# A change to a kernel

A Trainium2 kernel in raw Bass. Each change is traced through the code before it is run; then its result is given, and at the end why.

## The inputs

From the reference program:

~~~python
D_MODEL = 1024
BATCH = 1
SEQ = 256
DEPTH = 1
D_CONV = D_MODEL
CONV_WIDTH = 3
N_HEADS = 16
HEAD_DIM = 64
D_ATTN = N_HEADS * HEAD_DIM
ATTN_PATTERNS = ((128, 1), (512, 4), (2048, 16))
QB = 128
IN_COLS = 4 * D_CONV + 4 * D_ATTN + 2 * D_MODEL
EPS = 1e-6
DEPTH_2 = 2
N_MEM = 256
MAIN_W = 3 * D_MODEL // 4
N_HEADS_2 = MAIN_W // HEAD_DIM
MEM_HEADS = 4
MEM_W = D_MODEL - MAIN_W
MEM_HEAD_DIM = MEM_W // MEM_HEADS
MIX_W = MAIN_W + MEM_W
NSA_KV_HEADS = 1
NSA_KV_W = NSA_KV_HEADS * HEAD_DIM
CMP_LEN = 32
CMP_STRIDE = 16
CMP_HIDDEN = 4 * HEAD_DIM
SLC_BLOCK = 64
SLC_TOPK = 16
WINDOW = 512
NSA_Q_CHUNK = 64
FORCE_SCORE = 1.0e4
MOBA_BLOCK = 256
MOBA_TOPK = 3
MOBA_Q_CHUNK = 8
REL_BUCKETS = 32
REL_MAX_DIST = 128
D_FF = 2816
CONV_W = 3
N_A = DEPTH_2 // 2
N_B = DEPTH_2 - N_A
ALPHA = (2.0 * DEPTH_2) ** 0.25
BETA = (8.0 * DEPTH_2) ** -0.25
LN_EPS = 1e-5
NEG_INF = -1e30
TINY = 1e-30
A_IN = sum(A_IN_SIZES)
B_IN_SIZES = (MAIN_W, MEM_W)
B_IN = sum(B_IN_SIZES)
def setup_inputs(seed=0):
    out = dict(first_inputs(seed))
    for name, value in second_inputs(seed + 1).items():
        if name != "x":
            out[name + "_2"] = value
    return out
def setup_inputs(seed=0):
    import zlib
    import numpy as np
    out = dict(_drawn_inputs(seed))
    spreads = {}
    factors = {'norm_g': 3.77,
     'b_merge': 8.0,
     'final_g': 2.834,
     'a_cmp_pe_k_2': 8.0,
     'a_cmp_w1_k_2': 3.04,
     'a_cmp_w2_k_2': 3.168,
     'a_cmp_pe_v_2': 5.93,
     'a_w_mem_kv_2': 2.859,
     'b_w_mem_kv_2': 2.878,
     'ffn_conv_b_2': 8.0}
    for name, (base, spread) in spreads.items():
        noise = np.random.default_rng([zlib.crc32(name.encode()), seed]).standard_normal(out[name].shape)
        drawn = base * np.exp(spread * noise) if base else spread * noise
        out[name] = jnp.asarray(drawn.astype(out[name].dtype))
    for name, factor in factors.items():
        out[name] = (out[name] * factor).astype(out[name].dtype)
    return out
~~~

## The kernel

This version passes the check below. Parts that the changes do not touch are left out, as marked.

~~~python
from contextlib import ExitStack
import numpy as np
import concourse.bass as bass
from concourse import mybir
F32 = mybir.dt.float32
F32R = mybir.dt.float32r
BF16 = mybir.dt.bfloat16
ALU = mybir.AluOpType
ACT = mybir.ActivationFunctionType
AX = mybir.AxisListType
P = 128
T = 256
NT = T // P
D = 1024
# ... lines 15 to 17 left out
PAIRS2 = 6
NCMP = 15
# ... lines 20 to 27 left out
BIASW = 384
RELW = 512
CAUSAL = P + T
RING = 3
PER1 = 9
B_FIRST = KT
B_MIX = B_FIRST + PAIRS1 * PER1
B_KM0 = B_MIX + 3 * KT
B_NSA = B_KM0 + 2
# ... lines 37 to 47 left out
QUERY_BLOCK = (0, 1, 3, 5, 6, 7)
FILL_BLOCK = (2, 4, 8, 9)
PAIR_BANK = (5, 6, 4, 5, 6, 7, 6, 6, 6, 6)
FETCHED = {nm: (0, 1, 2, 3, 4, 5) if nm in ("n0", "n3") else (4, 5, 0, 1, 2, 3)
           for nm in ("n0", "n1", "n2", "n3", "n4")}
# ... lines 53 to 55 left out
WARM_PAIR = 6
WARM_SCORES = 4
def cmp_block(n):
    return B_CMP + n + n // 2
# ... lines 60 to 72 stand in the diff
    return before + 1
DEEP = 6
SLOT_SHIFT = 80
B_DEEP = B_KM0
def home_of(b):
    if b < B_DEEP:
        return b % RING
    m = (b - B_DEEP) % DEEP
    return RING + m if m < RING else (B_DEEP + m) % RING
def loads_of(b):
    if b < B_DEEP:
        return b // RING + 1
    earlier = len(range(home_of(b), B_DEEP, RING)) if home_of(b) < RING else 0
    return earlier + (b - B_DEEP) // DEEP + 1
def loads_per(b, blocks):
    return blocks // (RING if b < B_DEEP else DEEP)
class Chain:
    def __init__(self, engine, sem, per=0):
        self.engine, self.sem, self.per, self.n, self.i = engine, sem, per, 0, 0
    def begin(self, i):
        self.i, self.n = i, 0
    def link(self, instruction):
        self.n += 1
        instruction.then_inc(self.sem, 1)
        self.engine.wait_ge(self.sem, self.i * self.per + self.n if self.per else self.n)
    def end(self):
        assert self.n == self.per, self.n
def build_program(nc, a):
    ctx = ExitStack()
    with ctx:
        def sb(name, shape, dt=F32):
            return ctx.enter_context(nc.sbuf_tensor("sb_" + name, shape, dt))
# ... lines 105 to 107 left out
        bank = [two_banks[n // 2][:, n % 2 * 512:(n % 2 + 1) * 512] for n in range(4)]
# ... lines 109 to 111 left out
        raw = [sb(f"raw{n}", [P, KT, P]) for n in range(RING)]
        wh = [sb(f"wh{n}", [P, KT, P], F32R) for n in range(RING)]
        wl = [sb(f"wl{n}", [P, KT, P], F32R) for n in range(RING)]
        x_tok = sb("x_tok", [P, NT, D])
        z = sb("z", [P, NT, D])
# ... lines 117 to 123 stand in the diff
        flat = [sb(name, [P, 2 * KT * T + SLOT_SHIFT + 48], F32R) for name in ("mixh", "mixl")]
        mixh, mixl = [f[:, 0:2 * KT * T].rearrange("p (c k t) -> p c k t", c=2, k=KT) for f in flat]
        gates = sb("gates", [P, 2, KT, T])
# ... lines 127 to 134 left out
        bias = sb("bias", [P, 2, BIASW])
# ... lines 136 to 143 left out
        vm = sb("vm", [P, NT, T])
# ... lines 145 to 165 left out
        ident = sb("ident", [P, P])
        zeros = sb("zeros", [P, 512], BF16)
        relb = sb("relb", [33, 2 * PAIRS2])
# ... lines 169 to 174 stand in the diff
        relf = sc[0:2 * PAIRS2, 1, 0, :]
        hid_rows = sc[0:16, 1, 1, :]
        raw += [a4.rearrange("p a (b c) -> p (a b) c", c=P) for a4 in
                (gates[:, 0, 0:4, :], t_dg[:, :, :], gates[:, 0, 4:8, :])]
        for n in (2, 3, 0):
            place = slice(n * D + SLOT_SHIFT, (n + 1) * D + SLOT_SHIFT)
# ... lines 181 to 187 left out
        split_h, split_l, used = sem("split_h"), sem("split_l"), sem("used")
        gains_in, kv_free = sem("gains_in"), sem("kv_free")
        consts_in, ident_up, set_up = sem("consts_in"), sem("ident_up"), sem("set_up")
        dch, ach, pch = sem("dve_chain"), sem("act_chain"), sem("pool_chain")
# ... lines 192 to 197 left out
        S = {}
        norms = ["n0", "n1", "n2", "n3", "n4", "n5"]
        per_norm = {"sum": 2, "mean": 2, "var": 2, "rstd": 2, "z": 4, "x": 2, "half": 2, "off": 2,
                    "turned": KT, "xf": 6, "xf_act": 2, "xh": KT, "xl": KT}
        first_norm = {"sum": 1, "mean": 2, "x": 1, "half": 1, "off": 2}
# ... lines 203 to 209 left out
        def turned_x(nm, k):
            bk = bank[{"n0": (0, 1, 2, 3), "n3": (0, 1, 2, 4)}.get(nm, (4, 5, 6, 7))[k // 2]]
            return bk[:, (k % 2) * T:(k % 2 + 1) * T]
        def norm_wait(engine, nm, what, count):
            before = norms.index(nm) - first_norm.get(what, 0)
            engine.wait_ge(S[nm, what], before * per_norm[what] + count)
# ... lines 216 to 230 left out
            S["p3", what] = sem(f"p3_{what}")
# ... lines 232 to 235 left out
        def _(sp):
# ... lines 237 to 251 left out
            with sp.Fori(1, B_DEEP // RING) as i:
                for n in range(RING):
                    sp.wait_ge(split_l, i * RING + (n - RING + 1))
                    load(i * RING + n, n)
            for b in range(B_DEEP // RING * RING, B_DEEP):
                sp.wait_ge(split_l, b - RING + 1)
# ... lines 258 to 277 left out
            for n in range(2):
                cols = slice(n * 512, (n + 1) * 512)
                norm_wait(sp, "n5", "z", 3 + n)
                sp.dma_start(a["out"][0, P:2 * P, cols], x_tok[:, 1, cols]).then_inc(out_done, 16)
            sp.wait_ge(out_done, 16 * 3)
        @block.gpsimd
        def _(pool):
            chain = Chain(pool, pch)
            pool.memset(half[:, :], -0.5).then_inc(set_up, 1)
            chain.link(pool.memset(ident[:, :], 0.0))
            pool.affine_select(out=ident[:, :], in_=ident[:, :], compare_op=ALU.not_equal, fill=1.0,
# ... lines 289 to 291 left out
            pool.wait_ge(set_up, 6)
            def rstd(nm, t, eps):
                norm_wait(pool, nm, "var", t + 1)
                var, share = st[:, 6 + t:7 + t], 1.0 / D
# ... lines 296 to 303 stand in the diff
                    pool.dma_start(gb[:, 1, :], shift.partition_broadcast(P)).then_inc(gb_in, 16)
            def alibi(i):
                if not isinstance(i, int) or i:
                    pool.wait_ge(S["p1", "max"], i * 4)
                pool.dma_start(bias[:, :, 0:T], a["alibi"][bass.ds(i, 1)].rearrange(
                    "a p (h c) -> p (a h) c", h=2)).then_inc(S["p1", "bias_in"], 16)
            for t in range(NT):
                rstd("n0", t, EPS_RMS)
# ... lines 312 to 326 left out
            def relative(ph, i, per):
                if i > 0:
                    pool.wait_ge(S[ph, "max"], i * per)
                pool.dma_start(bias[:, :, :], skewed_rows(i)).then_inc(S[ph, "bias_in"], 16)
# ... lines 331 to 336 left out
            for i in range(PAIRS2):
# ... lines 338 to 348 left out
                for h in range(2):
                    for t in range(NT):
                        c = 8 + 2 * h + t
                        p = prc[i % 2][:, t, h, 0:NCMP]
                        pool.tensor_scalar(p, p, rg[:, c:c + 1], None, ALU.mult).then_inc(S["p3", "prob_pool"], 1)
# ... lines 354 to 369 left out
        def _(act):
            chain = Chain(act, ach)
            def make_high(b, more=0, slot=None):
                act.wait_ge(landed[home_of(b)], (loads_of(b) + more) * 16)
                act.activation(wh[slot_of(b) if slot is None else slot][:, :, :], raw[home_of(b)][:, :, :], ACT.Copy).then_inc(split_h, 1)
            def refill(i, b, per=RING):
                if isinstance(i, int):
                    i, b = 0, b + per * i
                    if b + RING >= N_BLOCKS:
                        return
                    act.wait_ge(used, used_before(b + RING))
                    make_high(b + RING)
                    return
                act.wait_ge(used, i * per + (b + 1))
                make_high(b + RING, i * loads_per(b + RING, per), slot_of(b + RING + per))
            def norm_var(nm, centred, soon=None):
                for t in range(1 if nm == "n4" else NT):
                    norm_wait(act, nm, "mean" if centred else "sum", t + 1)
                    if t:
                        norm_wait(act, nm, "var", t)
                    act.activation(sq[:, :], z[:, t, :], ACT.Square,
                                   bias=st[:, 4 + t:5 + t] if centred else 0.0,
                                   accum_out=st[:, 6 + t:7 + t]).then_inc(S[nm, "var"], 1)
                    if t == 0 and soon is not None:
                        refill(0, soon)
            def norm_high(nm, g, b):
                shift = [0.0 if b is None else gbt[:, b, k:k + 1] for k in range(KT)]
                for k in range(KT):
# ... lines 398 to 400 left out
                    act.activation(xh[:, k, :], turned_x(nm, k), ACT.Identity, scale=gbt[:, g, k:k + 1],
                                   bias=shift[k]).then_inc(S[nm, "xh"], 1)
                for k in (6, 7):
                    act.activation(xf[:, k, :], turned_x(nm, k), ACT.Identity, scale=gbt[:, g, k:k + 1],
                                   bias=shift[k]).then_inc(S[nm, "xf_act"], 1)
            def exps(ph, branch, h, causal=True, to=pr):
                for t in range(NT):
                    c = branch * 4 + h * 2 + t
                    cols = s384(t) if causal else slice(t * T, (t + 1) * T)
# ... lines 410 to 412 left out
            for t in range(NT):
                act.wait_ge(x_in[t], 16)
                act.activation(z[:, t, :], x_tok[:, t, :], ACT.Square,
                               accum_out=st[:, 6 + t:7 + t]).then_inc(S["n0", "var"], 1)
            act.wait_ge(gains_in, 16)
            def raw_high(k):
# ... lines 419 to 422 left out
                act.activation(xh[:, k, :], xf[:, k, :], ACT.Copy).then_inc(S["n0", "xh"], 1)
# ... lines 424 to 437 left out
            act.activation(t_d[:, :], bank[0][:, 0:T], ACT.Copy).then_inc(spread_s, 1)
            act.wait_ge(consts_in, 16 * 7)
            act.activation(bmh[:, :, :], bm[:, :, :], ACT.Copy, scale=0.5).then_inc(ach, 1)
            chain.n += 1
            act.wait_ge(ach, chain.n)
            def scaled_high(k):
                act.wait_ge(used, k + 1)
                act.wait_ge(p1_xm, k + 1)
                act.activation(xh[:, k, :], xf[:, k, :], ACT.Copy).then_inc(p1_xh, 1)
# ... lines 447 to 450 left out
            norm_wait(act, "n0", "rstd", 2)
# ... lines 452 to 454 left out
            def first(i):
                def made(p):
                    act.wait_ge(used, i * PER1 + (B_FIRST + p + 1))
# ... lines 458 to 464 left out
                act.activation(k_s[:, :], bank[1][:, 0:T], ACT.Copy).then_inc(S["p1", "free_act"], 1)
                again(1)
                made(2)
                act.activation(t_a[:, :], bank[2][:, 0:T], ACT.Copy).then_inc(S["p1", "free_act"], 1)
# ... lines 469 to 480 left out
                act.activation(t_c[:, :], bank[2][:, 0:T], ACT.Tanh, scale=0.5).then_inc(S["p1", "tz"], 1)
                again(5)
                made(6)
                act.activation(t_d[:, :], bank[0][:, 0:T], ACT.Tanh, scale=0.5).then_inc(S["p1", "ta"], 1)
# ... lines 485 to 489 left out
                act.activation(gates[:, 0, bass.ds(i, 1), :], bank[1][:, 0:T].unsqueeze(1), ACT.Tanh,
                               scale=0.5, bias=bmh[:, 0, bass.ds(i, 1)]).then_inc(S["p1", "free_act"], 1)
# ... lines 492 to 496 left out
                act.activation(gates[:, 1, bass.ds(i, 1), :], bank[2][:, 0:T].unsqueeze(1), ACT.Tanh,
                               scale=0.5, bias=bmh[:, 1, bass.ds(i, 1)]).then_inc(S["p1", "free_act"], 1)
# ... lines 499 to 502 left out
            def merge(i, buf=0):
                act.wait_ge(S["p2", "m"], i + 1)
                act.activation(mh[:, buf, :], t_c[:, :], ACT.Copy, scale=0.5).then_inc(S["p2", "mh"], 1)
            for j in range(KT // 2):
# ... lines 507 to 515 left out
                if j:
                    act.wait_ge(used, b + 5)
# ... lines 518 to 524 left out
                if j < 2:
                    part = slice(j * KT // 2, (j + 1) * KT // 2)
                    act.activation(memh[:, part, :], memf[:, part, :], ACT.Copy).then_inc(mem_h, 1)
# ... lines 528 to 530 left out
            def memory_keys(b):
                act.wait_ge(used, b + 2)
                for n in range(2):
                    act.activation(km[:, n, :], bank[2 + n][:, 0:T], ACT.Copy).then_inc(kv_free, 1)
# ... lines 535 to 539 left out
            def pt_evac(ph, want, dst, src):
                act.wait_ge(S[ph, "turned"], want)
                act.activation(dst, src, ACT.Copy).then_inc(S[ph, "pt_act"], 1)
# ... lines 543 to 568 left out
            act.wait_ge(used, b + 2)
            act.activation(ks2[0:DH, CMP:], bank[1][0:DH, 0:T], ACT.Copy).then_inc(S["p3", "free_act"], 1)
            act.activation(ks2[DH:P, CMP:], bank[1][0:DH, 0:T], ACT.Copy).then_inc(S["p3", "free_act"], 1)
            act.activation(kw2[0:DH, :], bank[1][DH:P, 0:T], ACT.Copy).then_inc(S["p3", "free_act"], 1)
            act.activation(kw2[DH:P, :], bank[1][DH:P, 0:T], ACT.Copy).then_inc(S["p3", "free_act"], 1)
            refill(0, b + 1)
            act.wait_ge(S["p3", "blk"], 1)
            act.activation(blkh[:, :, :, :], blk[:, :, :, :], ACT.Copy).then_inc(S["p3", "blkh"], 1)
            refill(0, b + 2)
            refill(0, b + 3)
            act.wait_ge(S["p3", "gate_in"], 1)
            act.activation(t_c[:, 72:144], t_c[:, 0:72], ACT.Tanh, scale=0.5).then_inc(S["p3", "free_act"], 1)
            def queries(i):
                n = QUERY_BLOCK[i]
# ... lines 583 to 592 stand in the diff
                    refill(0, pair_at(n))
# ... lines 594 to 600 stand in the diff
            for h in range(2):
                act.activation(vc[32 * h:32 * h + 16, :], bank[3][0:16, 192:256], ACT.Copy
                               ).then_inc(S["p3", "cmp"], 1)
            def branch_exps(i, br, heads=(0, 1)):
                for h in heads:
                    act.wait_ge(S["p3", "max"], i * 12 + (br * 4 + 2 * h + 2))
                    exps("p3", br, h, to=prs[i % 2])
            def compressed_exps(i):
# ... lines 609 to 611 left out
                for h in range(2):
                    for t in range(NT):
                        c = 8 + 2 * h + t
                        act.activation(prc[i % 2][:, t, h, 0:NCMP], scc[:, h, t, 0:NCMP], ACT.Exp,
                                       bias=mx[:, c:c + 1], scale=-1.0, accum_out=den[:, c:c + 1]
# ... lines 617 to 622 left out
            def nsa(i):
# ... lines 624 to 638 left out
                    memory_exps("pm3", 0)
                if i + 4 < PAIRS2:
                    queries(i + 4)
# ... lines 642 to 647 stand in the diff
            norm_var("n2", True, B_KM)
            refill(0, B_KM + 1)
            norm_high("n2", 2, 3)
            memory_keys(B_KM)
            def ffn(ph, layer, b0):
                def base(i, c):
                    act.activation(t_a[:, :], bank[2 * c][:, 0:T], ACT.Identity,
                                   bias=convf[:, layer, bass.ds(i, 1), 3], scale=convf[:, layer, bass.ds(i, 1), 2]
# ... lines 656 to 659 left out
                def high(i, c):
                    act.wait_ge(S[ph, "m"], i + 1)
                    act.activation(mh[:, c, :], t_c[:, :], ACT.Copy).then_inc(S[ph, "mh"], 1)
                def products(j):
# ... lines 664 to 668 left out
                    act.wait_ge(used, j * 6 + (b + 1))
# ... lines 670 to 675 left out
                    act.wait_ge(used, j * 6 + (b + 3))
# ... lines 677 to 683 left out
                    if not first:
                        act.wait_ge(used, j * 6 + (b + 5))
# ... lines 686 to 699 left out
            act.wait_ge(used, B_VM + 2)
# ... lines 701 to 703 left out
            act.wait_ge(used, B_QK)
            act.activation(v_both[:, 1, 0:512], bank[6][:, :], ACT.Copy).then_inc(v_up[1], 1)
            refill(0, B_QK - 1)
            def moba(i):
                b = B_QK + 2 * i
                act.wait_ge(used, b + 1)
                act.activation(q_s[:, :], bank[0][:, 0:T], ACT.Copy, scale=-0.125
                               ).then_inc(S["p5", "free_act"], 1)
                refill(0, b)
                act.wait_ge(used, b + 2)
                act.activation(k_s[:, :], bank[1][:, 0:T], ACT.Copy).then_inc(S["p5", "free_act"], 1)
# ... lines 715 to 725 left out
            for n in range(2):
                act.wait_ge(used, b + 1 + n)
                act.activation(qall[:, PAIRS2 + n, :], bank[n][:, 0:T], ACT.Copy, scale=-0.125
# ... lines 729 to 731 left out
            pt_evac("p5", 2 * PAIRS2 - 1, pt[:, 0, 0, 0:CAUSAL], bank[5][:, 0:CAUSAL])
            refill(0, b + 1)
            o_high("p5", PAIRS2 - 1, PAIRS2 - 1, 7)
# ... lines 735 to 740 stand in the diff
            for n in range(2):
                act.wait_ge(S["f1", "m"], FT - 1 + n)
                act.activation(two_banks[n][:, :], gb[:, n, :], ACT.Copy).then_inc(final_rows, 1)
            norm_var("n5", True)
        @block.vector
        def _(dve):
            chain = Chain(dve, dch)
            def make_low(b, more=0, slot=None):
                slot = slot_of(b) if slot is None else slot
# ... lines 750 to 752 left out
            def refill(i, b, per=RING):
                if isinstance(i, int):
                    i, b = 0, b + per * i
                    if b + RING >= N_BLOCKS:
                        return
                    make_low(b + RING)
                    return
                make_low(b + RING, i * per, slot_of(b + RING + per))
            def low(dst, src, high, s):
                dve.tensor_tensor(dst, src, high, ALU.subtract).then_inc(s, 1)
            def norm_x(nm, g, b, between={}):
                def fetch(k):
# ... lines 765 to 769 left out
                    if b is None:
                        dve.tensor_scalar(xf[:, k, :], ps, gbt[:, g, k:k + 1], None, ALU.mult
                                          ).then_inc(S[nm, "xf"], 1)
                    else:
                        dve.tensor_scalar(xf[:, k, :], ps, gbt[:, g, k:k + 1], gbt[:, b, k:k + 1],
                                          ALU.mult, ALU.add).then_inc(S[nm, "xf"], 1)
# ... lines 776 to 800 left out
            def norm_sum(nm, last_block, alpha, centred, x_from, fill=(), soon=None):
                fill = list(fill)
# ... lines 803 to 808 left out
                def mean(t, parts):
                    if parts == 1:
                        ins = dve.tensor_scalar(st[:, 4 + t:5 + t], st[:, t:t + 1], -1.0 / D, None, ALU.mult)
                    else:
                        ins = dve.tensor_scalar(st[:, 4 + t:5 + t], st[:, t:t + 1], st[:, 2:3], -1.0 / D,
                                                ALU.add, ALU.mult)
                    ins.then_inc(S[nm, "mean"], 1)
                def gained_last(t):
                    dve.wait_ge(final_rows, 1)
                    norm_wait(dve, nm, "mean", t + 1)
# ... lines 819 to 821 left out
                norm_wait(dve, nm, "half", 1)
                ins = add_up(0, slice(0, D), 0)
# ... lines 824 to 826 left out
                else:
                    ins.then_inc(S[nm, "sum"], 1)
                if nm == "n5":
                    gained_last(0)
                norm_wait(dve, nm, "half", 2)
                if nm == "n4":
                    for n in range(2):
                        cols = slice(n * D // 2, (n + 1) * D // 2)
                        if n:
                            dve.wait_ge(used, last_block + 1)
                        chain.link(dve.scalar_tensor_tensor(out=z[:, 1, cols], in0=x_tok[:, 1, cols], scalar=alpha,
                                                            in1=ysum[1][:, cols], op0=ALU.mult, op1=ALU.add))
                        chain.link(dve.bn_stats(pieces[:, 6 * n:6 * n + 6], z[:, 1, cols]))
                    norm_wait(dve, nm, "mean", 1)
                    dve.bn_aggr(moments[:, :], pieces[:, :]).then_inc(S[nm, "mean"], 1)
                    norm_wait(dve, nm, "mean", 2)
                    norm_wait(dve, nm, "var", 1)
                    dve.sem_inc(S[nm, "var"], 1)
                else:
                    chain.link(add_up(1, slice(0, D // 2), 2))
                    dve.wait_ge(used, last_block + 1)
                    ins = add_up(1, slice(D // 2, D), 1)
                if nm == "n4":
                    pass
                elif centred:
                    chain.link(ins)
                    mean(1, 2)
                else:
                    ins.then_inc(S[nm, "sum"], 1)
                if nm == "n5":
                    def shifted_last(t, cols):
                        norm_wait(dve, nm, "off", t + 1)
                        norm_wait(dve, nm, "rstd", t + 1)
                        dve.wait_ge(final_rows, 2)
                        return dve.scalar_tensor_tensor(out=x_tok[:, t, cols], in0=x_tok[:, t, cols],
                                                        scalar=st[:, 10 + t:11 + t], in1=two_banks[1][:, cols],
                                                        op0=ALU.mult, op1=ALU.add)
                    shifted_last(0, slice(0, D)).then_inc(S[nm, "z"], 2)
                    gained_last(1)
# ... lines 866 to 874 stand in the diff
                            dve.tensor_scalar(part, part, moments[:, 0:1], st[:, 10 + t:11 + t],
                                              ALU.subtract, ALU.mult).then_inc(S[nm, "z"], 1)
                        elif centred:
                            dve.tensor_scalar(part, part, st[:, 4 + t:5 + t], st[:, 10 + t:11 + t],
                                              ALU.add, ALU.mult).then_inc(S[nm, "z"], 1)
                        else:
                            dve.tensor_scalar(part, part, st[:, 10 + t:11 + t], None,
                                              ALU.mult).then_inc(S[nm, "z"], 1)
                    if t == 0 and soon is not None:
                        refill(0, soon)
                    if t == NT - 1:
                        for b in fill:
                            refill(0, b)
            def gained(nm, t):
                dve.wait_ge(gb_in, 16 + 32 * (norms.index(nm) - 1))
                return dve.tensor_tensor(x_tok[:, t, :], z[:, t, :], gb[:, 0, :], ALU.mult)
# ... lines 891 to 898 left out
            def score_min(ph, branch, h, src, guard, lead=0, turned=True):
                dve.sem_inc(seen, 1)
                for t in range(NT):
                    c = branch * 4 + h * 2 + t
                    keys = slice(P, T) if t == 0 else slice(0, T)
                    add = bias[:, h, keys]
                    if turned:
                        add = bias[:, h, BIASW - keys.stop:BIASW - keys.start][:, ::-1]
                    cols = slice(s384(t).start + lead * (t + 1), s384(t).stop + lead * (t + 1))
# ... lines 908 to 910 left out
            def scale_probs(ph, branch, h, factor, causal=True, p=pr):
                for t in range(NT):
                    c = branch * 4 + h * 2 + t
                    cols = s384(t) if causal else slice(t * T, (t + 1) * T)
                    dve.tensor_scalar(p[:, branch, h, cols], p[:, branch, h, cols],
                                      factor[:, c:c + 1], None, ALU.mult).then_inc(S[ph, "prob"], 1)
# ... lines 917 to 933 left out
            def scaled(k):
                norm_wait(dve, "n0", "xl", k + 1)
                dve.tensor_tensor(xf[:, k, :], xf[:, k, :], t_d[:, :], ALU.mult).then_inc(p1_xm, 1)
            def scaled_low(k):
                dve.wait_ge(used, k + 1)
# ... lines 939 to 950 left out
            for t in range(NT):
                norm_wait(dve, "n0", "rstd", t + 1)
# ... lines 953 to 970 left out
            norm_wait(dve, "n0", "rstd", 1)
            dve.tensor_scalar(v_all[:, 0, :], ysum[0][:, :], st[:, 10:11], None, ALU.mult).then_inc(v_up[0], 1)
# ... lines 973 to 976 left out
            def first(i):
                def made(p):
                    dve.wait_ge(used, i * PER1 + (B_FIRST + p + 1))
# ... lines 980 to 1014 left out
                dve.scalar_tensor_tensor(out=t_f[:, :], in0=t_c[:, :], scalar=1.0, in1=bank[2][:, 0:T],
                                         op0=ALU.add, op1=ALU.mult).then_inc(S["p1", "free_dve"], 1)
                dve.wait_ge(S["p1", "free_dve"], i * 4 + 8)
                dve.scalar_tensor_tensor(out=t_e[:, :], in0=t_f[:, :], scalar=0.5, in1=t_b[:, :],
                                         op0=ALU.mult, op1=ALU.mult).then_inc(S["p1", "yc"], 1)
# ... lines 1020 to 1022 left out
                dve.scalar_tensor_tensor(out=t_f[:, :], in0=t_d[:, :], scalar=1.0, in1=bank[0][:, 0:T],
                                         op0=ALU.add, op1=ALU.mult).then_inc(S["p1", "free_dve"], 1)
# ... lines 1025 to 1030 left out
                dve.scalar_tensor_tensor(out=t_g[:, :], in0=bank[7][:, 0:T], scalar=0.5, in1=t_f[:, :],
                                         op0=ALU.mult, op1=ALU.mult).then_inc(S["p1", "ya"], 1)
# ... lines 1033 to 1042 left out
            def part_c(i, b, c):
                dve.wait_ge(used, b)
# ... lines 1045 to 1049 left out
            def part_a(i, b, c):
                dve.wait_ge(used, b)
# ... lines 1052 to 1059 left out
            def part_low(i, c):
                dve.wait_ge(S["p2", "mh"], i + 1)
                dve.scalar_tensor_tensor(out=ml[:, c, :], in0=t_c[:, :], scalar=0.5, in1=mh[:, c, :].bitcast(F32),
                                         op0=ALU.mult, op1=ALU.subtract).then_inc(S["p2", "ml"], 1)
# ... lines 1064 to 1135 left out
            dve.wait_ge(used, b + 1)
            chain.link(dve.memset(blk[:, :, :, :], 0.0))
            for s in range(2):
                for par in range(2):
                    src = bank[0][s * DH:(s + 1) * DH, 0:T].rearrange("p (n l) -> p l n", l=16)
                    for lo in range(2):
                        dst = blk[par * DH:(par + 1) * DH, s, 8 * lo:8 * lo + 8, 0:NCMP]
                        taps = pe_kv[par * DH:(par + 1) * DH, s, 8 * lo:8 * lo + 8].unsqueeze(2)
                        ins = dve.tensor_tensor(dst, src[:, par:16:2, lo:lo + NCMP],
                                                taps.to_broadcast([DH, 8, NCMP]), ALU.add)
                        if (s, par, lo) != (1, 1, 1):
                            ins.then_inc(S["p3", "parts"], 1)
            ins.then_inc(S["p3", "blk"], 1)
# ... lines 1149 to 1152 left out
            dve.wait_ge(used, b + 4)
# ... lines 1154 to 1156 left out
            dve.tensor_copy(v_s[:, :, :], vg[:, :, 0:P]).then_inc(S["p3", "free_dve"], 1)
            refill(0, b + 3)
            dve.wait_ge(S["p3", "free_act"], 5)
            dve.tensor_scalar(g_nsa[:, :, :], t_c[:, 72:144].rearrange("p (t g) -> p t g", t=NT), 0.5, 0.5,
                              ALU.mult, ALU.add).then_inc(S["p3", "gate"], 1)
            def filler(i):
                n = FILL_BLOCK[i]
                bk = bank[PAIR_BANK[n]]
                dve.wait_ge(used, pair_at(n) + 1)
# ... lines 1166 to 1181 stand in the diff
                        first_key = (P if t == 0 else 0) + CMP_LEN - 1
                        last_at = BIASW - 1 - (first_key + CMP_STRIDE * (NCMP - 1))
                        dve.tensor_tensor_reduce(
                            scc[:, h, t, 0:NCMP], bank[h][:, (CMP + P) * t:(CMP + P) * t + NCMP],
                            bias[:, h, last_at:BIASW - first_key:CMP_STRIDE][:, ::-1],
                            1.0, NO_KEY, ALU.add, ALU.min, mx[:, c:c + 1]).then_inc(S["p3", "max"], 1)
            def branch_probs(i, n):
                gate = g_nsa[:, :, i * 6:i * 6 + 6].rearrange("p t (h r) -> p r h t", r=3)
                c = slice(4 * n, 4 * n + 4)
                dve.wait_ge(S["p3", "exp"], i * 12 + 4 * n + 4)
                chain.link(dve.tensor_scalar(deng[:, c], den[:, c], TINY, None, ALU.max))
                chain.link(dve.reciprocal(rden[:, c], deng[:, c]))
                if i and n:
                    dve.wait_ge(S["p3", "prob_pool"], 8 * (i - 1) + 4 * n)
                dve.tensor_tensor(rg[:, c].rearrange("p (h t) -> p h t", h=2),
                                  rden[:, c].rearrange("p (h t) -> p h t", h=2),
                                  gate[:, (1, 2, 0)[n]], ALU.mult).then_inc(S["p3", "rg"], 1)
# ... lines 1199 to 1202 left out
            def windowed(i):
                dve.wait_ge(S["p3", "rg"], 3 * i + 2)
                for h in range(2):
                    for t in range(NT):
                        c = 4 + 2 * h + t
                        p = prs[i % 2][:, 1, h, s384(t)]
                        dve.tensor_scalar(p, p, rg[:, c:c + 1], None, ALU.mult).then_inc(S["p3", "prob_last"], 1)
# ... lines 1210 to 1222 stand in the diff
            branch_probs(0, 0)
            for h in range(2):
                selected(0, h)
            for n in (1, 2):
                branch_probs(0, n)
            def nsa(i):
# ... lines 1229 to 1232 left out
                def compressed_out():
                    dve.wait_ge(S["p3", "turned"], i * 5 + 5)
                    for t in range(NT):
# ... lines 1236 to 1246 stand in the diff
                    selected(i + 1, 0)
                    if not early:
                        for h in range(2):
                            window_out(h)
                        branch_probs(i + 1, 1)
                        compressed_out()
# ... lines 1253 to 1260 stand in the diff
                else:
                    memory_softmax("pm3", 0)
                    for h in range(2):
# ... lines 1264 to 1274 stand in the diff
            norm_sum("n2", B_KM - 1, ALPHA, True, "n1", soon=B_KM)
            norm_x("n2", 2, 3)
            refill(0, B_KM + 1)
            def ffn(ph, layer, b0, nm):
                cf = Chain(dve, dchf[layer], 1)
                def taps(i, c):
                    cf.begin(i)
                    dve.wait_ge(S[ph, "base"], i + 1)
                    cf.link(dve.scalar_tensor_tensor(out=t_a[:, 1:T], in0=bank[2 * c][:, 0:T - 1],
                                                     scalar=convf[:, layer, bass.ds(i, 1), 1], in1=t_a[:, 1:T],
                                                     op0=ALU.mult, op1=ALU.add))
                    dve.scalar_tensor_tensor(out=t_a[:, 2:T], in0=bank[2 * c][:, 0:T - 2],
                                             scalar=convf[:, layer, bass.ds(i, 1), 0], in1=t_a[:, 2:T],
                                             op0=ALU.mult, op1=ALU.add).then_inc(S[ph, "free_a"], 1)
                    cf.end()
                def gated(i, b, c):
                    dve.wait_ge(used, b)
                    dve.wait_ge(S[ph, "g"], i + 1)
                    dve.tensor_tensor(t_c[:, :], bank[2 * c + 1][:, 0:T], t_b[:, :], ALU.mult
# ... lines 1294 to 1332 left out
            dve.wait_ge(used, B_QK)
# ... lines 1334 to 1370 left out
        def _(pe):
            def stationary(slot, out, mov_h, mov_l, k0=0, k1=KT, split=0, made=None):
# ... lines 1373 to 1382 left out
                if k1 == KT:
                    last.then_inc(used, 1)
            def two_stationary(b, nm):
# ... lines 1386 to 1392 left out
                for k in range(KT):
                    x_ready(nm)(k)
                    for n in range(2):
                        last = pe.matmul(bank[n][:, 0:T], wh[slot_of(b + n)][:, k, :], xl[:, k, :],
                                         start=False, stop=k == KT - 1)
                        if k == KT - 1:
                            last.then_inc(used, 1)
            def wide(slot, part, bk, sh, sl, tiles=(0, 1)):
# ... lines 1401 to 1410 left out
                if tiles[-1] == NT - 1:
                    last.then_inc(used, 1)
            def x_rows(nm, slot, parts, out, n_first=False):
# ... lines 1414 to 1425 left out
                last.then_inc(used, 1)
# ... lines 1427 to 1444 left out
            def row(slot, th, tl, start, stop, bank7_read=None):
                for t in range(NT):
                    last = row_tile(slot, th, tl, t, start, stop, bank7_read)
                last.then_inc(used, 1)
            def last_rows(b, first, second, half, first_made=(), second_made=()):
# ... lines 1450 to 1456 left out
                row_tile(slot_of(b + 1), *second, 0, False, True).then_inc(half, 1)
# ... lines 1458 to 1471 left out
            def turn_x(nm, t):
                for k in range(KT):
                    if k % 4 == 0:
                        norm_wait(pe, nm, "z", 2 * t + k // 4 + 1)
                    ins = pe.transpose(turned_x(nm, k)[:, t * P:(t + 1) * P], z[:, t, k * P:(k + 1) * P], ident[:, :])
                    if t == NT - 1:
                        ins.then_inc(S[nm, "turned"], 1)
            def scores(outs, q, k, s, lead=0):
                for t in range(NT):
                    cols = slice(s384(t).start + lead * t, s384(t).stop + lead * (t + 1))
# ... lines 1482 to 1504 left out
            for t in range(NT):
                pe.wait_ge(x_in[t], 16)
                for k in range(KT):
                    ins = pe.transpose(turned_x("n0", k)[:, t * P:(t + 1) * P], x_tok[:, t, k * P:(k + 1) * P],
# ... lines 1509 to 1636 left out
            def pair_block(n):
                ready(pair_at(n) + 1)
                bk = bank[PAIR_BANK[n]]
# ... lines 1640 to 1687 left out
            pe.wait_ge(S["p3", "fill"], 1)
# ... lines 1689 to 1698 left out
            def nsa(i):
                if i + 1 < PAIRS2:
                    pair_scores(i + 1)
                else:
                    pe.wait_ge(S["p3", "max"], 12 * PAIRS2)
                    pe.wait_ge(S["p3", "fill"], 1)
                    memory_scores("pm3", 0)
                pair_turn(i, 0)
                if i == 0:
                    pe.wait_ge(S["p3", "fill"], 2)
# ... lines 1709 to 1712 left out
                else:
                    pe.wait_ge(S["p3", "fill"], 3)
# ... lines 1715 to 1779 left out
            pe.wait_ge(S["p3", "fill"], 3)
# ... lines 1781 to 1794 left out
            norm_wait(pe, "n3", "mean", 1)
# ... lines 1796 to 1841 left out
                stationary(slot_of(b + n), bank[n][:, 0:T], xm, xml)
            moba_turn(PAIRS2 - 1)
            pe.wait_ge(fa, 2 * PAIRS2 + 2)
            memory_scores("pm5", 0)
# ... lines 1846 to 1851 stand in the diff
def _columns(w, c0, width=P):
    k = w.shape[0] // P
    part = w.reshape(k, P, -1)[:, :, c0:c0 + width]
    return part.transpose(1, 0, 2)
def _stream(v):
# ... lines 1857 to 1896 left out
    fill = [_columns(aw, qm), _columns(aw, qm + P)] + wide(kv_a[:, T:2 * T])
# ... lines 1898 to 1900 left out
        add(fill[FILL_BLOCK.index(n)] if n in FILL_BLOCK else _columns(aw, QUERY_BLOCK.index(n) * P))
# ... lines 1902 to 1986 left out
~~~

## The check

Each version is built for the chip and then run in the instruction-level simulator with its race detector on. The run must end, and the outputs must be finite and agree with the reference within bounds. A version can fail by a data race, a semaphore race, a deadlock, NaN or inf, wrong values, a read of memory that it has not written, or a refusal by the build. The simulator fills memory that was never written with NaN and refuses most reads of bytes that still belong to an earlier tile. The race detector takes semaphore waits and drains, with what follows from them, as order. Queue order serves between TensorE's matmuls and transposes, except in the row-tile case below; on another engine it does not order a compute instruction's write after an earlier compute instruction's read, whatever the distance. It also counts as data races, when nothing orders them, two engines on one PSUM bank and 32-partition quadrant, reads included; two matmuls from different row tiles of one tiling mode into one bank and quadrant; and two Pool instructions in which different Q7 cores both read or both write the same 16 partitions, the cores being counted from each operand's start partition. A wait on an engine's compute instruction covers its earlier compute instructions. Most reads of SBUF or PSUM bytes last written under another tensor's name are refused, padding included.

## Change 1, to the kernel above

~~~diff
--- before.py
+++ after.py
@@ -60,13 +60,14 @@
 def pair_at(n):
     return B_CMP + 3 * n + 2 if n < CMP_BLOCKS // 2 else B_CMP + CMP_BLOCKS + n
 EXTRA = {b + n: RING + n for b, count in ((B_KM0, 3), (B_KM, 2), (B_VM, 2), (B_FFN1, 2)) for n in range(count)}
+EXTRA.update({pair_at(4): RING, pair_at(5): RING + 1, pair_at(9): RING})
 def slot_of(b):
     if b in EXTRA:
         return EXTRA[b]
     return (b - sum(e < b for e in EXTRA)) % RING
 def used_before(b):
     if b in EXTRA:
-        return B_KM0 - 3
+        return max([e + 1 for e in EXTRA if e < b and EXTRA[e] == EXTRA[b]], default=B_KM0 - 3)
     before = b - RING
     while sum(n not in EXTRA for n in range(before, b)) < RING:
         before -= 1
@@ -117,7 +118,6 @@
         bm = sb("bm", [P, 2, KT])
         bmh = sb("bmh", [P, 2, KT])
         st = sb("st", [P, 16])
-        pieces, moments = sb("pieces", [P, 12]), sb("moments", [P, 2])
         xh = sb("xh", [P, KT, T], F32R)
         xl = sb("xl", [P, KT, T], F32R)
         gb = sb("gb", [P, 2, D])
@@ -169,6 +169,8 @@
         convw = sb("convw", [P, KT, 4])
         convf = sb("convf", [P, 2, FT, 4])
         half = sb("half", [P, 1])
+        pieces, moments = sb("pieces", [P, 12]), sb("moments", [P, 2])
+        shift_0 = sb("shift_0", [P, 1])
         xf = pt[:, :, :, :].rearrange("p b a (s t) -> p (b a s) t", s=2)
         blk = pt[:, 0, 0, :].rearrange("p (s l n) -> p s l n", s=2, l=16)
         onehot = sc[0:33, 0, 0, :]
@@ -296,8 +298,11 @@
                 if nm == "n4" and t:
                     var, share = moments[:, 1:2], 1.0
                 chain.link(pool.tensor_scalar(st[:, 8 + t:9 + t], var, share, eps, ALU.mult, ALU.add))
-                pool.tensor_tensor(st[:, 10 + t:11 + t], st[:, 8 + t:9 + t], half[:, :],
-                                   ALU.pow).then_inc(S[nm, "rstd"], 1)
+                ins = pool.tensor_tensor(st[:, 10 + t:11 + t], st[:, 8 + t:9 + t], half[:, :], ALU.pow)
+                if nm == "n4" and t == 0:
+                    chain.link(ins)
+                    ins = pool.tensor_tensor(shift_0[:, :], st[:, 4:5], st[:, 10:11], ALU.mult)
+                ins.then_inc(S[nm, "rstd"], 1)
             def load_gb(gain, shift):
                 pool.dma_start(gb[:, 0, :], gain.partition_broadcast(P)).then_inc(gb_in, 16)
                 if shift is not None:
@@ -583,10 +588,14 @@
                 act.wait_ge(used, pair_at(n) + 1)
                 act.activation(qall[:, i, :], bank[PAIR_BANK[n]][:, 0:T], ACT.Copy, scale=-0.125
                                ).then_inc(S["p3", "q"], 1)
-                refill(0, pair_at(n))
+                if n != 5:
+                    refill(0, pair_at(5 if n == 3 else n))
             for n in range(4):
                 refill(0, cmp_block(2 * n))
                 refill(0, cmp_block(2 * n + 1))
+                if n == 3:
+                    refill(0, pair_at(3))
+                    refill(0, pair_at(4))
                 if n in QUERY_BLOCK:
                     queries(QUERY_BLOCK.index(n))
                 else:
@@ -594,7 +603,6 @@
             act.wait_ge(S["p3", "hid_in"], 1)
             act.activation(hid[:, :, :, :], bank[3][:, 0:64].rearrange("p (s h n) -> p s h n", s=2, h=2),
                            ACT.Gelu_apprx_tanh).then_inc(S["p3", "hid"], 1)
-            refill(0, pair_at(4))
             act.wait_ge(S["p3", "w2"], 1)
             act.activation(ks2[0:DH, 0:CMP], bank[3][0:DH, 128:144], ACT.Copy).then_inc(S["p3", "cmp"], 1)
             act.activation(ks2[DH:P, 0:CMP], bank[3][0:DH, 128:144], ACT.Copy).then_inc(S["p3", "cmp"], 1)
@@ -642,6 +650,10 @@
                 elif i < 4:
                     refill(0, pair_at(6 + i))
                 o_high("p3", i, i, 7)
+                if i == 3:
+                    act.wait_ge(used, pair_at(9) + 1)
+                    act.activation(vm[:, :, :], bank[PAIR_BANK[9]][:, :].rearrange("p (t c) -> p t c", t=NT),
+                                   ACT.Copy).then_inc(S["p3", "fill"], 1)
             for i in range(PAIRS2):
                 nsa(i)
             finish("pm3", B_ROWS0)
@@ -735,6 +747,11 @@
             memory_exps("pm5", 0)
             finish("pm5", B_ROWS1)
             norm_var("n4", True)
+            norm_wait(act, "n4", "rstd", 1)
+            for n in range(2):
+                cols = slice(n * 512, (n + 1) * 512)
+                act.activation(z[:, 0, cols], z[:, 0, cols], ACT.Identity, scale=st[:, 10:11],
+                               bias=shift_0[:, :]).then_inc(S["n4", "z"], 1)
             norm_high("n4", 6, 7)
             ffn("f1", 1, B_FFN1)
             act.wait_ge(gb_in, 16 + 32 * 4)
@@ -866,9 +883,11 @@
                     for n in range(2):
                         shifted_last(1, slice(n * 512, (n + 1) * 512)).then_inc(S[nm, "z"], 1)
                     return
-                for t in range(NT):
+                for t in range(1 if nm == "n4" else 0, NT):
                     norm_wait(dve, nm, "rstd", t + 1)
                     norm_wait(dve, nm, "mean" if centred else "sum", t + 1)
+                    if nm == "n4":
+                        norm_wait(dve, nm, "z", 2)
                     for n in range(2):
                         part = z[:, t, n * 512:(n + 1) * 512]
                         if nm == "n4" and t:
@@ -1166,16 +1185,15 @@
                 if i < 2:
                     dve.tensor_scalar(qall[:, PAIRS2 + i, :], bk[:, 0:T], -0.125, None, ALU.mult
                                       ).then_inc(S["p3", "fill"], 1)
-                elif i == 3:
-                    dve.tensor_copy(vm[:, :, :], bk[:, :].rearrange("p (t c) -> p t c", t=NT)
-                                    ).then_inc(S["p3", "fill"], 1)
-                refill(0, pair_at(n))
-            def branch_mins(i):
+                refill(0, pair_at({4: 5, 8: 7}.get(n, n)))
+            def branch_mins(i, between=None):
                 dve.wait_ge(S["p3", "bias_in"], i * 16 + 16)
                 for br in range(2):
                     for h in range(2):
                         dve.wait_ge(S["p3", "s"], i * 4 + (2 * br + h + 1))
                         score_min("p3", br, h, bank[2 * br + h], NO_KEY, CMP if br == 0 else 0)
+                if between is not None:
+                    between()
                 for h in range(2):
                     for t in range(NT):
                         c = 8 + 2 * h + t
@@ -1210,13 +1228,14 @@
             for n in range(4):
                 refill(0, cmp_block(2 * n))
                 if n == 3:
+                    refill(0, cmp_block(2 * n + 1))
                     dve.wait_ge(used, cmp_block(2 * n + 1) + 1)
                     dve.tensor_copy(hid_rows, bank[3][0:16, :]).then_inc(S["p3", "hid_out"], 1)
-                refill(0, cmp_block(2 * n + 1))
+                refill(0, cmp_block(2 * n + 1) if n < 3 else pair_at(3))
                 if n == FILL_BLOCK[0]:
                     filler(0)
                 else:
-                    refill(0, pair_at(n))
+                    refill(0, pair_at(4 if n == 3 else n))
             filler(1)
             dve.wait_ge(S["p3", "gate"], 1)
             branch_mins(0)
@@ -1236,11 +1255,11 @@
                         dve.tensor_copy(ptc[0:32 + NCMP, t * P:(t + 1) * P], bank[4 + t][0:32 + NCMP, CAUSAL:]
                                         ).then_inc(S["p3", "pt_dve"], 1)
                 if i + 1 < PAIRS2:
-                    branch_mins(i + 1)
                     early = i in (0, 4)
-                    if early:
+                    def both_windows():
                         for h in range(2):
                             window_out(h)
+                    branch_mins(i + 1, both_windows if early else None)
                     branch_probs(i + 1, 0)
                     if early:
                         compressed_out()
@@ -1253,8 +1272,6 @@
                     selected(i + 1, 1)
                     if early:
                         branch_probs(i + 1, 1)
-                    if i == 0:
-                        refill(0, pair_at(QUERY_BLOCK[3]))
                     branch_probs(i + 1, 2)
                     if i + 1 == PAIRS2 - 1:
                         windowed(i + 1)
@@ -1264,11 +1281,13 @@
                         window_out(h)
                     compressed_out()
                     memory_probs("pm3", 0)
-                if i + 4 < PAIRS2:
-                    refill(0, pair_at(QUERY_BLOCK[i + 4]))
-                elif i < 4:
+                if i == PAIRS2 - 4:
                     filler(i)
+                elif i in (1, 3):
+                    refill(0, pair_at(6 if i == 1 else 8))
                 o_low("p3", i, i, 7)
+                if i == PAIRS2 - 1:
+                    refill(0, pair_at(9))
             for i in range(PAIRS2):
                 nsa(i)
             finish("pm3", B_ROWS0)
@@ -1846,6 +1865,7 @@
             moba_out(PAIRS2 - 1)
             finish("pm5", "p5", B_ROWS1, S["n4", "half"])
             warm_up(WARM_SETUP)
+            norm_wait(pe, "n4", "mean", 2)
             for t in range(NT):
                 turn_x("n4", t)
             ffn("f1", B_FFN1, "n4")
~~~

### Trace

1. Hunks in order.
- `EXTRA` gains `pair_at(4)`, `pair_at(5)`, `pair_at(9)` in slots 3, 4, 3; `used_before` of an extra block becomes one past the previous tenant of its slot.
- `pieces`, `moments` move down; new SBUF `shift_0` [128,1].
- Pool `rstd`: for n4, t=0, writes `shift_0 = st[:,4:5] * st[:,10:11]`, which now carries `S["n4","rstd"]`.
- ACT `queries` and the cmp loop: refills reordered.
- ACT: `refill(0, pair_at(4))` after Gelu removed.
- ACT `nsa(3)`: new copy of `bank[6]` into `vm`, raising `S["p3","fill"]`.
- ACT n4: normalises `z[:,0,:]` in two halves, raising `S["n4","z"]`.
- DVE `norm_sum`: skips t=0 for n4, waits z ≥ 2.
- DVE `filler`: `vm` copy removed, refill index remapped; `branch_mins` takes `between`.
- DVE cmp loop and `nsa`: refills reordered; `window_out` moved inside `branch_mins`.
- PE: waits n4 mean ≥ 2 before `turn_x("n4")`.

2. Block numbers. `cmp_block(n) = B_CMP + n + n//2` gives offsets 0,1,3,4,6,7,9,10 for eight blocks, so `CMP_BLOCKS` is 8 by the loop `range(4)` over `2n`, `2n+1`. `pair_at` gives 2,5,8,11 and then 12..17 for n=4..9. With c = `B_CMP`, `refill(0,b)` makes block b+3. New extras: c+12 (slot 3), c+13 (slot 4), c+17 (slot 3).

3. ACT refill order. Is every block made once and in order, as `split_h` is a plain count? n=0: arguments c+0, c+1, `queries(0)` c+2. n=1: c+3, c+4, c+5. n=2: c+6, c+7, else-branch c+8. n=3: c+9, c+10, c+11, c+12, then `queries(2)` with n=3 refills `pair_at(5)` = c+13. `queries(3)` (n=5, line left out) now refills nothing. `nsa(0)`, `nsa(1)`: `queries(4)`, `queries(5)` give c+14, c+15; i=2,3 give `pair_at(8)`, `pair_at(9)` = c+16, c+17. The sequence c..c+17 is complete and ascending.

4. ACT refill waits, with ring slots skipping extras.
- Argument c+9 makes c+12: extra. Slot 3 earlier held `B_KM0`, so the wait is `used >= B_KM0+1`. Argument c+10 makes c+13, waits `B_KM0+2`. Both are long met and guard the real previous tenant. `B_KM0+2` = `B_NSA` sits in slot 5, untouched.
- Makes c+14: non-extras going back are c+11, c+10, c+9, so `used >= c+10`. c+15: `c+11`. c+16: `c+12`. PE needs blocks up to c+11 for these, all made earlier.
- Makes c+17: previous slot-3 extra is c+12, wait `c+13`, implied by `act.wait_ge(used, pair_at(n)+1)` = c+15 in `queries(4)`.
- c+18: back over c+16, c+15, c+14, wait c+15. c+19: c+16. c+20: c+17.
- `B_KM` in slot 3 now waits c+18, `B_KM+1` waits c+14; `B_VM` and `B_FFN1` wait on `B_KM`, `B_VM` tenants. All name earlier blocks, so no cycle arises among the slot waits alone.

Can the wait `used >= c+12` in `queries(2)` stall? PE finishes c+10 and c+11 with lows made at arguments c+7, c+8, which DVE issues in trip n=2. It does not.

5. DVE refill order. n=0..2: c..c+8 (`filler(0)` with n=2 maps to itself). n=3: c+9, c+10, then the `hid_rows` copy, then `pair_at(3)` c+11, then `pair_at(4)` c+12. `filler(1)`: n=4 maps to c+13. `nsa(0)`: nothing. `nsa(1)`: c+14. `nsa(2)`: `filler(2)`, n=8 maps to c+15. `nsa(3)`: c+16. `nsa(5)`: c+17. Complete and ascending, so `split_l`, which frees `raw` for SP, still counts blocks in order.

6. Does the later DVE schedule starve anyone? Lows are made for c+17 in `nsa(1)`, c+18 in `nsa(2)`, c+19 in `nsa(3)`, c+20 at the end of `nsa(5)`. `filler(2)` waits `used >= c+17`, needing lows to c+16, made in `filler(1)`. ACT in `nsa(3)` waits `used >= c+18`, needing low c+17 from `nsa(1)`. ACT's high of c+20 in `nsa(3)` needs its load, issued after `split_l` passes a block six earlier on the deep ring (c+14), already done; that SP wait is left out. c+18 onward are blocks after the pairs, used in `finish`. `make_low`'s waits are left out. DVE's `refill` argument c+10 ahead of the `hid_rows` copy needs ACT's high of c+13, whose wait does not depend on `hid_out`. No stall shows.

7. `S["p3","fill"]`. DVE raises 1 at `filler(0)`, 2 at `filler(1)`; `filler(2)` never raised it. ACT raises 3. Is ACT's increment ordered after DVE's second? PE waits `fill >= 2` in `nsa(0)`, before the work that `o_high("p3", 3, ...)` follows, so waits of 1 and 2 are met by DVE alone. The total stays 3.

8. `bank[6]` and `vm`. The Trainium skill, PSUM — Partial Sum Buffer, states that two engines on one bank and quadrant collide, reads included. ACT's read follows `used >= c+18`. DVE's `filler(2)` reads `bank[6]` for c+16 only in form: with i=2 it reads nothing. ACT's own `queries(5)` read precedes. The next PE write to `bank[6]` must follow `fill >= 3`; `pe.wait_ge(S["p3","fill"], 3)` stands in PE's `nsa` else-branch and again later, carrying the same count the DVE copy carried. Which trip takes that branch is left out. If it were met before ACT can finish `o_high` of i=3 it would deadlock; DVE's copy came before `o_low(3)`, ACT's comes after `o_high(3)`, which needs PE's output of pair 3. The condition line is left out. fp32 PSUM to fp32 SBUF on ACT is legal.

9. `both_windows` inside `branch_mins(i+1)`. It moves from after the compressed reduces to before them. Those reduces read `bank[h]` after the `S["p3","s"]` waits already passed in the loop above. `window_out`'s body is left out; its counts on other semaphores keep their order, and `max` still ends at 12 per pair.

10. n4, `shift_0`. Pool waits var ≥ 1; ACT's Square waited mean ≥ 1, so `st[:,4:5]` is written. `chain.link(ins)` waits for `st[:,10:11]`; the chain has `per=0`, so the extra link counts itself. Rstd count stays 2. ACT waits rstd ≥ 1, so `shift_0` is written before its read. Value: z·rstd + (−mean·rstd) equals (z − mean)·rstd. n4 runs once, so `shift_0` has no rewrite.

11. ACT in-place write of `z[:,0,:]` against its own Square read: rstd ≥ 1 follows var ≥ 1, which that Square raised. Other readers of `z[:,0,:]` come after z counts.

12. `S["n4","z"]`: ACT gives 1, 2; DVE waits `z >= 2` before 3, 4. PE's waits 1..4 keep their meaning. The removed DVE t=0 trip took waits on rstd 1 and mean 1, subsumed by rstd 2 and mean 2, and `refill(0, soon)`; the n4 call is left out, and ACT's `norm_var("n4", True)` passes no `soon`.

13. PE transposes of n4 write banks 4..7. DVE reads `ysum[1]` for tile 1; formerly DVE's z increment covered those reads, now ACT raises z 1 and 2. `norm_wait(pe, "n4", "mean", 2)` follows `bn_aggr`, which follows the chained `ysum[1]` reads. The gap is closed by that line.

14. Weighing. Refill sequences are complete on both engines, slot waits name true previous tenants, and semaphore totals hold. The riskiest new access is PE's transposes over banks DVE is still reading, closed by `norm_wait(pe, "n4", "mean", 2)`; next is ACT's late read of `bank[6]`, guarded by `fill >= 3` at a trip whose condition is left out. The printed lines show no fault, so a pass is forecast.

Verdict before the run: it passes the check (chance of passing: 66 in 100).

### Result

The version passed the check. It also gave the right result on a Trainium2 chip.

## Why change 1 passed

A near version failed with a data race:

~~~text
PsumBankConflict: PSUM bank conflict (core 0): PE WRITE(ysum1) and the earlier DVE READ(ysum1) both use PSUM bank 6, partitions 0-31, and nothing orders them: the earlier instruction is DVE instruction #1086 and engine PE is only synchronized with DVE instructions through #1085.
[cut]
~~~

From that version to this one:

~~~diff
--- before.py
+++ after.py
@@ -1866,4 +1866,5 @@
             finish("pm5", "p5", B_ROWS1, S["n4", "half"])
             warm_up(WARM_SETUP)
+            norm_wait(pe, "n4", "mean", 2)
             for t in range(NT):
                 turn_x("n4", t)
~~~

The weakest place is the start of `turn_x("n4", t)`. Its transposes write `bank[(4, 5, 6, 7)[k // 2]]` once `S["n4","z"]` is met. Before the change DVE raised z counts 1 and 2 after its own chained reads of `ysum[1]`, so PE's z wait covered those reads. Now ACT raises both counts after rstd ≥ 1, which follows only var ≥ 1 and mean ≥ 1 of tile 0. That leaves DVE's `scalar_tensor_tensor(..., in1=ysum[1][:, cols], ...)` unordered against the transposes.

`norm_wait(pe, "n4", "mean", 2)` closes this: the second mean increment rides on `bn_aggr`, issued after both chained `ysum[1]` reads, and a wait on an engine's compute instruction covers its earlier compute instructions.

The near version lacks only that line. Its message names PE WRITE(ysum1) against DVE READ(ysum1) in bank 6, partitions 0-31, with PE synchronized through #1085 and the read at #1086. Bank 6 is the target of k = 4, 5, which wait z ≥ 2 at t = 0. The added wait stands directly before `turn_x`, and the transposes at t = 1 wait z ≥ 3, which DVE raises after those reads, so the pair is such a t = 0 transpose and a `ysum[1]` read.

The rule comes from the message and from the Trainium skill, PSUM — Partial Sum Buffer: two engines on one bank and quadrant at once collide, with an error status and wrong data for the reader. The near version on a chip: not run.

The trace in hindsight. Step 13 decided it, and step 14 ranked it first: ACT's z counts no longer cover DVE's `ysum[1]` reads, and the mean ≥ 2 wait does.



Several steps rested on left-out lines. Step 2 took `CMP_BLOCKS` = 8 from `range(4)`. Step 6 lacked `make_low`'s waits and SP's deep-ring wait. Step 8 lacked the condition of PE's `fill >= 3` branch. Step 9 lacked `window_out`'s body, and step 12 the n4 call's `soon` and `fill`. Step 13 assumed `ysum[1]` lies in banks 4..7; the message shows `ysum1` using bank 6, one of the two banks that its 1024 fp32 columns fill.

The pass settles the step 8 deadlock doubt, the refill order and the moved `window_out` for this run.

To carry over. When the instruction that raises a semaphore moves to another engine, list the earlier accesses of the old engine that the count covered by coming after them, PSUM reads above all. Check that each waiter that then writes those banks still has a wait that covers the old engine's last such read.
